# A change to a kernel

A Trainium2 kernel in Tile for eight cores. Each change is traced through the code before it is run; then its result is given, and at the end why.

## The inputs

From the reference program:

~~~python
D_MODEL = 1024
BATCH = 1
SEQ = 2048
DEPTH = 1
GRID_W = 64
CTX_LEN = 256
ROPE_THETA = 10000.0
Q_BLOCK = 128
EPS = 1e-6
MLA_HEADS = 6
MLA_NOPE = 64
MLA_ROPE = 32
MLA_V = 64
MLA_Q_RANK = 256
MLA_KV_RANK = 128
GQA_HEADS = 6
GQA_KV_HEADS = 2
GQA_HEAD_DIM = 64
CONV_WIDTH = 256
D_FF = 4 * D_MODEL
MLA_OUT = MLA_HEADS * MLA_V
GQA_OUT = GQA_HEADS * GQA_HEAD_DIM
MIX_WIDTH = MLA_OUT + GQA_OUT + CONV_WIDTH
GQA_KV_W = GQA_KV_HEADS * GQA_HEAD_DIM
KV_COLS = MLA_KV_RANK + MLA_ROPE + 2 * GQA_KV_W
Q_COLS = MLA_Q_RANK + GQA_HEADS * GQA_HEAD_DIM
IN_COLS = KV_COLS + Q_COLS + 3 * CONV_WIDTH
ALPHA = (2.0 * DEPTH) ** 0.25
BETA = (8.0 * DEPTH) ** -0.25
N_MOD = 6
kernel_name = "hybrid_mla_gqa_shortconv_dit_trunk"
_drawn_inputs = setup_float32
def setup_float32(seed: int = 0) -> dict:
    key = jax.random.key(0)
    ks = jax.random.split(key, 24)
    nrm = jax.random.normal
    f32 = jnp.float32
    d = D_MODEL
    return {
        "x": nrm(ks[0], (BATCH, SEQ, d), f32),
        "c": nrm(ks[1], (BATCH, d), f32),
        "ctx": nrm(ks[2], (BATCH, CTX_LEN, d), f32),
        "c_ctx": nrm(ks[3], (d,), f32),
        "w_ada": nrm(ks[4], (DEPTH, d, N_MOD * d), f32) * (0.5 * d ** -0.5),
        "b_ada": nrm(ks[5], (DEPTH, N_MOD * d), f32) * 0.01,
        "w_in": nrm(ks[6], (DEPTH, d, IN_COLS), f32) * d ** -0.5,
        "g_cq": 1.0 + 0.1 * nrm(ks[7], (DEPTH, MLA_Q_RANK), f32),
        "w_uq": nrm(ks[8], (DEPTH, MLA_Q_RANK, MLA_HEADS * (MLA_NOPE + MLA_ROPE)), f32) * MLA_Q_RANK ** -0.5,
        "g_ckv": 1.0 + 0.1 * nrm(ks[9], (DEPTH, MLA_KV_RANK), f32),
        "w_ukv": nrm(ks[10], (DEPTH, MLA_KV_RANK, MLA_HEADS * (MLA_NOPE + MLA_V)), f32) * MLA_KV_RANK ** -0.5,
        "g_qn": 1.0 + 0.1 * nrm(ks[11], (DEPTH, GQA_HEAD_DIM), f32),
        "g_kn": 1.0 + 0.1 * nrm(ks[12], (DEPTH, GQA_HEAD_DIM), f32),
        "w_conv": nrm(ks[13], (DEPTH, 3, CONV_WIDTH), f32) * 3.0 ** -0.5,
        "w_o": nrm(ks[14], (DEPTH, MIX_WIDTH, d), f32) * (BETA * MIX_WIDTH ** -0.5),
        "ln1_g": 1.0 + 0.1 * nrm(ks[15], (DEPTH, d), f32),
        "ln1_b": 0.02 * nrm(ks[16], (DEPTH, d), f32),
        "w_mlp1": nrm(ks[17], (DEPTH, d, D_FF), f32) * d ** -0.5,
        "w_mlp2": nrm(ks[18], (DEPTH, D_FF, d), f32) * (BETA * D_FF ** -0.5),
        "ln2_g": 1.0 + 0.1 * nrm(ks[19], (DEPTH, d), f32),
        "ln2_b": 0.02 * nrm(ks[20], (DEPTH, d), f32),
    }
def setup_float32(seed=0):
    import zlib
    import numpy as np
    out = dict(_drawn_inputs(seed))
    spreads = {}
    factors = {'ctx': 8.0,
     'c_ctx': 8.0,
     'b_ada': 6.302,
     'g_cq': 8.0,
     'w_uq': 7.373,
     'g_ckv': 8.0,
     'g_qn': 8.0,
     'g_kn': 8.0,
     'ln1_b': 2.875,
     'ln2_b': 2.957}
    for name, (base, spread) in spreads.items():
        noise = np.random.default_rng([zlib.crc32(name.encode()), seed]).standard_normal(out[name].shape)
        drawn = base * np.exp(spread * noise) if base else spread * noise
        out[name] = __import__('jax').numpy.asarray(drawn.astype(out[name].dtype))
    for name, factor in factors.items():
        out[name] = (out[name] * factor).astype(out[name].dtype)
    return out
def setup_inputs():
    return {k: jnp.asarray(v).astype(jnp.bfloat16) for k, v in setup_float32(0).items()}
~~~

## The kernel

This version passes the check below. Parts that the changes do not touch are left out, as marked.

~~~python
import numpy as np
import concourse.bass as bass
import concourse.tile as tile
from concourse import mybir
from concourse.libnrt import PhysicalAddress, get_dma_mask_from_physical, logical_to_physical_core_id
BF = mybir.dt.bfloat16
FH = mybir.dt.float16
F32 = mybir.dt.float32
ACT = mybir.ActivationFunctionType
ALU = mybir.AluOpType
AX = mybir.AxisListType
ALPHA = 2.0 ** 0.25
EPS = 1e-6
ET = mybir.EngineType
S = 2048
RG = [list(range(8))]
def input_shard_spec():
    ax = ("core_a", "core_b", "hbm")
    return {
        "x": (None, ax, None),
        "ctx": (None, ax, None),
        "c": (None, ax),
        "c_ctx": (ax,),
        "w_ada": (None, ax, None),
    }
def _tables():
    pos = np.arange(S)
    row, col = pos // 64, pos % 64
    def cs(dim):
        nf = dim // 4
        inv = 10000.0 ** (-np.arange(nf, dtype=np.float64) / nf)
        ang = np.concatenate([row[:, None] * inv, col[:, None] * inv], axis=-1)
        cos = np.repeat(np.cos(ang), 2, axis=1).T
        sin = np.repeat(np.sin(ang), 2, axis=1).T.copy()
        sin[0::2] *= -1.0
        return cos, sin
    c64, s64 = cs(64)
    c32, s32 = cs(32)
    g = np.stack([np.tile(c64, (2, 1)), np.tile(s64, (2, 1))], axis=1)
    m = np.stack([np.tile(c32, (4, 1)), np.tile(s32, (4, 1))], axis=1)
    return g.astype(np.float16), m.astype(np.float16)
def kernel(tc: tile.TileContext, ins: dict, outs: list) -> None:
# ... lines 43 to 58 left out
    with ExitStack() as es:
        cp = es.enter_context(tc.sbuf_pool(name="const", bufs=1))
        big = es.enter_context(tc.sbuf_pool(name="big", bufs=1))
        wk = es.enter_context(tc.sbuf_pool(name="wk", bufs=2))
        ps = es.enter_context(tc.psum_pool(name="ps", bufs=1))
        def S1(shape, dt=F32, name="s1"):
            return ps.tile(shape, dt, tag="s1", bufs=2, name=name)
        def S2(shape, dt=F32, name="s2"):
            return ps.tile(shape, dt, tag="s2", bufs=3, name=name)
        def PV(shape, dt=F32, name="pv"):
            return ps.tile(shape, dt, tag="pv", bufs=1, name=name)
        M1 = cp.tile([128, 8, 32], F32, name="M1")
        M2 = cp.tile([128, 8, 32], F32, name="M2")
        KG = big.tile([128, 2, 2304], FH, tag="KG", name="KG")
        KT2 = [big.tile([128, 3, 2304], FH, tag=f"B{i + 1}", name=f"KT{i}") for i in range(2)]
        VG = big.tile([128, 8, 2, 130], FH, tag="VG", name="VG")
        VM = big.tile([128, 8, 2, 390], FH, tag="C", name="VM")
        VCGr = big.tile([32, 8, 130], FH, tag="VCGr", name="VCGr")
        VCMr = big.tile([32, 8, 390], FH, tag="VCMr", name="VCMr")
        HB = cp.tile([128, 10, 4], FH, name="HB")
        man = ExitStack()
        man.enter_context(tc.manual_schedule(engines={ET.PE, ET.Activation, ET.DVE, ET.Pool, ET.SP}))
        ccr = cp.tile([128, 2], BF, name="ccr")
        wada = big.tile([128, 6144], BF, tag="wada", name="wada")
        cstt = cp.tile([128, 3, 128], FH, name="cstt")
        ident = cstt[:, 0, :]
        swp = cstt[:, 1, :]
        xin = big.tile([128, 2, 1024], BF, tag="xin", name="xin")
        zin = big.tile([32, 1024], BF, tag="KTs", name="zin")
        winA = big.tile([128, 8, 1056], BF, tag="A1", name="winA")
        winB = big.tile([128, 8, 768], BF, tag="A2", name="winB")
        winv = ins["w_in"][0].rearrange("(j p) c -> p j c", p=128)
        prA = cp.tile([48, 128], BF, name="prA")
        prC = cp.tile([5, 128], BF, name="prC")
        prB = cp.tile([22, 128], BF, name="prB")
        rg = cp.tile([128, 2, 256], FH, name="rg")
        rm = cp.tile([128, 2, 256], FH, name="rm")
        wukv = cp.tile([128, 768], BF, name="wukv")
        wuq = cp.tile([128, 2, 576], BF, name="wuq")
# ... lines 98 to 111 left out
        warm = cp.tile([128, 512], BF, name="warm")
        nc.vector.memset(warm[:], 1.0)
        epsc = cp.tile([128, 2], F32, name="epsc")
        nc.vector.memset(epsc[:, 0:1], EPS)
        nc.vector.memset(epsc[:, 1:2], EPS / ALPHA ** 2)
        onesf = cp.tile([128, 128], BF, name="onesf")
        nc.vector.memset(onesf[:], 1.0)
        bonesf = cp.tile([128, 128], BF, name="bonesf")
# ... lines 120 to 124 left out
        CC = ccs.enter_context(tc.collective(
            replica_groups=RG,
            shared_outs=[M1[:], M2[:], KG[0:64], KT2[0][0:96], KT2[1][0:96], VG[:], VM[:], VCGr[:], VCMr[:], HB[:]], sems=8))
        def send(k, dst, src, pat):
            return CC.remote_dma_broadcast_einops(dst, src, remote_sem=CC.sems[k], repeat=pat)
        def heat(n):
            w = PV([128, 512], name="wm")
            for _ in range(n):
                nc.tensor.matmul(w[:], lhsT=warm[:, 0:128], rhs=warm[:], start=True, stop=True)
        sc = cp.tile([128, 2], F32, name="sc")
# ... lines 135 to 137 left out
        sh = cp.tile([128, 2], FH, name="sh")
# ... lines 139 to 144 left out
        ads = cp.tile([128, 32], F32, name="ads")
# ... lines 146 to 159 left out
        identb = cp.tile([128, 128], BF, name="identb")
        nc.vector.tensor_copy(identb[:], ident)
        PAD16 = 33632256.0
        KTs = big.tile([96, 6, 288], FH, tag="KTs2", name="KTs")
        KGs = big.tile([64, 2, 288], FH, tag="KGs", name="KGs")
        VGs = big.tile([128, 2, 2, 65], FH, tag="VGs", name="VGs")
        VMs = big.tile([128, 2, 6, 65], FH, tag="VMs", name="VMs")
        VCGs = big.tile([32, 2, 65], FH, tag="VCGs", name="VCGs")
        VCMs = big.tile([32, 6, 65], FH, tag="VCMs", name="VCMs")
        QT = big.tile([128, 6, 256], FH, tag="QT", name="QT")
        QG = big.tile([128, 6, 256], FH, tag="QG", name="QG")
        AM = [cp.tile([128, 2, 128], FH, name=f"AM{i}") for i in range(2)]
# ... lines 172 to 179 left out
        def pad(e, K, r0):
            e.memset(K[r0:128].rearrange("p h c -> p (h c)").bitcast(F32), PAD16)
# ... lines 182 to 193 left out
        for j in range(8):
            nc.tensor.transpose(tpc[:, j, :], zin[:, j * 128:(j + 1) * 128], identb[0:32, 0:32])
        pps = PV([128, 64], BF, name="pps")
        nc.tensor.transpose(pps[:, 0:48], prA[:], identb[0:48, 0:48])
        pT = cp.tile([128, 48], F32, name="pT")
        nc.vector.tensor_copy(pT[:], pps[:, 0:48])
        bT = pT[:, 0:48]
        nc.vector.tensor_scalar(pT[:, 8:16], pT[:, 8:16], 1.0, None, op0=ALU.add)
        heat(7)
        ppc = PV([128, 64], BF, name="ppc")
        nc.tensor.transpose(ppc[:, 0:5], prC[:], identb[0:5, 0:5])
        pC = cp.tile([128, 5], F32, name="pC")
        gqs = cp.tile([128, 3], F32, name="gqs")
        Mx = cp.tile([128, 16, 2], F32, name="Mx")
        nc.vector.tensor_reduce(Mx[:].rearrange("p t c -> p (t c)"), M1[:].rearrange("p r f -> p f r"), AX.X, ALU.add)
        nc.vector.tensor_tensor(Mx[:], Mx[:], bT[:, 0:16].unsqueeze(2).to_broadcast([128, 16, 2]), op=ALU.add)
        uT = big.tile([128, 8, 288], FH, tag="uT", name="uT")
        ct = wk.tile([128, 8, 32], F32, tag="t1", name="ct")
        JO = [0, 4, 1, 5, 2, 6, 3, 7]
        for j in JO:
            tp = tps[j // 4]
            jj = j % 4
            if j < 4:
                nc.vector.tensor_scalar(uT[:, j, 0:256], tp[:, jj, :], Mx[:, 8 + j, 0:1], Mx[:, j, 0:1], op0=ALU.mult, op1=ALU.add)
            else:
                nc.scalar.activation(uT[:, j, 0:256], tp[:, jj, :], ACT.Identity, scale=Mx[:, 8 + j, 0:1], bias=Mx[:, j, 0:1])
            if j == 0:
                nc.vector.tensor_tensor(ct[:], tpc[:], Mx[:, 8:16, 1:2].to_broadcast([128, 8, 32]), op=ALU.mult)
                nc.vector.tensor_tensor(uT[:, :, 256:288], ct[:], Mx[:, 0:8, 1:2].to_broadcast([128, 8, 32]), op=ALU.add)
        def proj(ps_ap, c0, n, rows=288):
            for k, j in enumerate(JO):
                l = winA[:, j, c0:c0 + n] if c0 < 1056 else winB[:, j, c0 - 1056:c0 - 1056 + n]
                nc.tensor.matmul(ps_ap, lhsT=l, rhs=uT[:, j, 0:rows], start=(k == 0), stop=(k == 7))
        def square(pp, rows):
            sq = wk.tile([128, rows], BF, tag="sq", bufs=3, name="sq")
            nc.scalar.activation(sq[:], pp, ACT.Square)
            return sq
        def stat(sqs, onesm, rows, mk):
            st = mk([128, rows], name="st")
            for i, sq in enumerate(sqs):
                nc.tensor.matmul(st[:], lhsT=onesm, rhs=sq[:], start=(i == 0), stop=(i == len(sqs) - 1))
            return st
        def rstd(st, n, rows):
            r = wk.tile([128, rows], F32, tag="rstd", bufs=3, name="rstd")
            nc.scalar.activation(r[:], st[:], ACT.Ln, scale=1.0 / n, bias=epsc[:, 0:1])
            nc.scalar.activation(r[:], r[:], ACT.Exp, scale=-0.5)
            return r
        nc.vector.tensor_copy(pC[:], ppc[:, 0:5])
        nc.vector.tensor_scalar(gqs[:, 0:1], pC[:, 2:3], 0.125, None, op0=ALU.mult)
# ... lines 243 to 247 left out
        def vgt(t):
            nn = 128 if t < 2 else 32
            for j in range(8):
                nc.tensor.matmul(vg[0:nn, t, :], lhsT=uT[:, j, t * 128:t * 128 + nn], rhs=winA[:, j, 288:416], start=(j == 0), stop=(j == 7))
        def sendK(k, K, Ks):
            n1 = send(k, K[:, :, 0:2048].rearrange("p h (r c) -> p h r c", r=8), Ks[:, :, 0:256], "R p h f -> S p h R f")
            n2 = send(k, K[:, :, 2048:2304].rearrange("p h (r c) -> p h r c", r=8), Ks[:, :, 256:288], "R p h f -> S p h R f")
            CC.wait_inc(CC.sems[k], n1 + n2, acquire=[K])
        def sendV(k, V, Vs, VCr, VCs):
            n1 = send(k, V[:].rearrange("p r t c -> p r (t c)"), Vs[:].rearrange("p t h c -> p (t h c)"), "R p f -> S p R f")
            n2 = send(k, VCr[:], VCs[:].rearrange("p h c -> p (h c)"), "R p f -> S p R f")
            CC.wait_inc(CC.sems[k], n1 + n2, acquire=[V[:], VCr[:]])
        VCG = big.tile([128, 2, 130], FH, tag="VCG", name="VCG")
        VCM = big.tile([128, 2, 390], FH, tag="VCM", name="VCM")
# ... lines 262 to 265 left out
        def gq_proj(jj):
            if jj == 2:
                gqp[2] = S2([128, 256], name="gq2")[:]
            proj(gqp[jj], 672 + jj * 128, 128, rows=256)
            sqq.append(square(gqp[jj], 256))
        gqn = [None] * 3
        rq_ = [None] * 3
        def gq_fin(jj, st):
            rq_[jj] = rstd(st, 64, 256)
        def gq_nrm(jj):
            gqn[jj] = wk.tile([128, 256], FH, tag="gqn", bufs=2, name="gqn")
            nc.vector.scalar_tensor_tensor(gqn[jj][:], gqp[jj], gqs[:, 0:1], rq_[jj][:], op0=ALU.mult, op1=ALU.mult)
        def gq_rope(jj):
            rq = S2([128, 256], name="rq")
            nc.tensor.matmul(rq[:], lhsT=swp, rhs=gqn[jj][:], start=True, stop=True)
            t1 = wk.tile([128, 256], F32, tag="t1", name="t1")
            t2 = wk.tile([128, 256], F32, tag="t2", name="t2")
            nc.gpsimd.tensor_tensor(t1[:], gqn[jj][:], rg[:, 0, :], op=ALU.mult)
            nc.vector.tensor_tensor(t2[:], rq[:], rg[:, 1, :], op=ALU.mult)
            for i in range(2):
                q = slice(i * 64, i * 64 + 64)
                nc.vector.tensor_tensor(QG[0:64, jj * 2 + i, :], t1[q], t2[q], op=ALU.add)
        stg = stat([sqg], bonesf[:], 288, PV)
        r_g = rstd(stg, 64, 288)
        gq_proj(0)
        gkn = wk.tile([128, 288], FH, tag="gkn", bufs=1, name="gkn")
        nc.vector.scalar_tensor_tensor(gkn[:], gk[:], pC[:, 1:2], r_g[:], op0=ALU.mult, op1=ALU.mult)
        vgt(0)
        st0 = stat([sqq[0]], bonesf[:], 256, S2)
        rot = PV([128, 256], name="rot")
        nc.tensor.matmul(rot[:], lhsT=swp, rhs=gkn[:, 0:256], start=True, stop=True)
        t1 = wk.tile([128, 256], F32, tag="t1", name="t1")
        t2 = wk.tile([128, 256], F32, tag="t2", name="t2")
        nc.vector.tensor_tensor(t1[:], gkn[:, 0:256], rg[:, 0, :], op=ALU.mult)
        for h in range(2):
            nc.scalar.copy(KGs[0:64, h, 256:288], gkn[h * 64:h * 64 + 64, 256:288])
        gq_fin(0, st0)
        gq_proj(1)
        nc.vector.tensor_tensor(t2[:], rot[:], rg[:, 1, :], op=ALU.mult)
        for h in range(2):
            q = slice(h * 64, h * 64 + 64)
            nc.vector.tensor_tensor(KGs[0:64, h, 0:256], t1[q], t2[q], op=ALU.add)
        sendK(1, KG[0:64], KGs)
        nc.vector.memset(winB[0:1, 0, 0:2], 0.0)
# ... lines 310 to 312 left out
        vgt(2)
        st1 = stat([sqq[1]], bonesf[:], 256, PV)
        nc.scalar.copy(VCGs[:, :, 0:64], vg[0:32, 2, :].rearrange("p (h c) -> p h c", h=2))
        gq_fin(1, st1)
        nc.scalar.copy(VGs[:, :, :, 0:64], vg[:, 0:2, :].rearrange("p t (h c) -> p t h c", h=2))
        gq_rope(0)
# ... lines 319 to 333 left out
        ckn = big.tile([128, 288], FH, tag="ckn", name="ckn")
        nc.scalar.copy(ckn[:], ck[:])
        pk = wk.tile([128, 288], FH, tag="pk", bufs=1, name="pk")
        kps = wk.tile([96, 288], FH, tag="kps", bufs=1, name="kps")
        kpr = wk.tile([96, 288], FH, tag="kpr", bufs=1, name="kpr")
        wuv = wukv[:].rearrange("p (h c) -> p h c", c=128)[:, :, 64:128]
        cqn = big.tile([128, 2, 256], FH, tag="cqn", name="cqn")
        X = {}
        def m_stat():
            stc = stat([sqc], onesf[:], 288, PV)
            X["rc"] = rstd(stc, 128, 288)
        def m_kp():
            kp = S2([128, 288], name="kp")
            for jj in range(2):
                for a in range(4):
                    nc.tensor.matmul(kp[32 * a:32 * a + 32, :], lhsT=winA[:, 2 * a + jj, 128:160], rhs=uT[:, 2 * a + jj, 0:288], start=(jj == 0), stop=(jj == 1))
            nc.scalar.copy(pk[:], kp[:])
        def m_ckn():
            nc.vector.scalar_tensor_tensor(ckn[:], ckn[:], pC[:, 0:1], X["rc"][:], op0=ALU.mult, op1=ALU.mult)
        def m_kpr():
            rot2 = PV([128, 256], name="rot2")
            kp2 = S2([128, 288], name="kp2")
            nc.tensor.matmul(kp2[64:96, :], lhsT=cstt[:, 2, 0:32], rhs=pk[:], start=True, stop=True)
            nc.tensor.matmul(rot2[64:96, :], lhsT=cstt[:, 2, 32:64], rhs=pk[:, 0:256], start=True, stop=True)
            nc.scalar.copy(kps[64:96], kp2[64:96, :])
            u1 = wk.tile([96, 256], F32, tag="t1", name="u1")
            u2 = wk.tile([96, 256], F32, tag="t2", name="u2")
            nc.gpsimd.tensor_tensor(u1[64:96], kps[64:96, 0:256], rm[64:96, 0, :], op=ALU.mult)
            nc.vector.tensor_tensor(u2[64:96], rot2[64:96, :], rm[64:96, 1, :], op=ALU.mult)
            nc.vector.tensor_tensor(kpr[64:96, 0:256], u1[64:96], u2[64:96], op=ALU.add)
            nc.scalar.copy(kpr[64:96, 256:288], kps[64:96, 256:288])
        def m_kn(h):
            kn = S2([128, 288], name="kn")
            for a in range(2):
                c = (h + a) * 128
                nc.tensor.matmul(kn[64 * a:64 * a + 64, :], lhsT=wukv[:, c:c + 64], rhs=ckn[:], start=True, stop=True)
            for a in range(2):
                nc.scalar.copy(KTs[0:64, h + a, :], kn[64 * a:64 * a + 64, :])
        def m_pe(i):
            nc.scalar.copy(KTs[64:96, 3 * i:3 * i + 3, :], kpr[64:96, :].unsqueeze(1).to_broadcast([32, 3, 288]))
            sendK(3 + 2 * i, KT2[i][0:96], KTs[:, 3 * i:3 * i + 3, :])
        def m_vp(t):
            nn = 128 if t < 2 else 32
            vp = S2([128, 6, 64], name="vp")
            nc.tensor.matmul(vp[0:nn], lhsT=ckn[:, t * 128:t * 128 + nn], rhs=wuv, start=True, stop=True)
            nc.scalar.copy(VMs[:, t, :, 0:64] if t < 2 else VCMs[:, :, 0:64], vp[0:nn])
        def m_v():
            sendV(4, VM, VMs, VCMr, VCMs)
            for i in range(4):
                nc.sync.dma_start(VCM[32 * i:32 * i + 32, :, :], VCMr[:].rearrange("p (t i) c -> p t i c", i=4)[:, :, i, :])
        def q_cq(i):
            cqp[i] = S2([128, 256], name="cq")[:]
            proj(cqp[i], 416 + i * 128, 128, rows=256)
            X["sq%d" % i] = square(cqp[i], 256)
            nc.scalar.copy(cqn[:, i, :], cqp[i])
        def q_stat():
            stq = stat([X["sq0"], X["sq1"]], onesf[:], 256, PV)
            X["rq"] = rstd(stq, 256, 256)
        def q_cqn():
            for i in range(2):
                nc.vector.scalar_tensor_tensor(cqn[:, i, :], cqn[:, i, :], gqs[:, 1 + i:2 + i], X["rq"][:], op0=ALU.mult, op1=ALU.mult)
        mixT = big.tile([128, 8, 256], FH, tag="mixT", name="mixT")
        prx = big.tile([128, 2, 258], FH, name="prx")
        pr = prx[:, :, 1:257]
        cbs = big.tile([128, 2, 256], FH, name="cbs")
        chs = [None, None]
        def conv_a(j):
            a = S2([128, 256], name="cva")
            proj(a[:], 1056 + j * 128, 128, rows=256)
            chs[j] = wk.tile([128, 256], FH, tag="sq", bufs=3, name="chs")
            nc.scalar.copy(chs[j][:], a[:])
        def conv_b(j):
            a = S2([128, 256], name="cvc")
            proj(a[:], 1568 + j * 128, 128, rows=256)
            nc.scalar.copy(pr[:, j, :], a[:])
            nc.gpsimd.tensor_tensor(pr[:, j, :], pr[:, j, :], chs[j][:], op=ALU.mult)
        def conv_c(j):
            b = S2([128, 256], name="cvb")
            proj(b[:], 1312 + j * 128, 128, rows=256)
            nc.scalar.copy(cbs[:, j, :], b[:])
        def halo():
            hal = cp.tile([128, 2, 2], FH, name="hal")
            nc.gpsimd.tensor_copy(hal[:, 0, :], pr[:, :, 0])
            nc.gpsimd.tensor_copy(hal[:, 1, :], pr[:, :, 255])
            n = send(7, HB[:, 1:9, :], hal[:].rearrange("p a b -> p (a b)"), "R p f -> S p R f")
            CC.wait_inc(CC.sems[7], n, acquire=[HB[:]])
        ad2 = {}
        def ada2(q):
            if q == 0:
                ad2["p"] = S2([128, 32], name="adp2")
                ad2["s"] = cp.tile([128, 32], F32, name="ads2")
            for t in range(q * 16, q * 16 + 16):
                nc.tensor.matmul(ad2["p"][:, t:t + 1], lhsT=wada[:, 2048 + t * 128:2048 + (t + 1) * 128], rhs=sh[:, 0:1], start=True, stop=True)
            if q == 1:
                nc.scalar.copy(ad2["s"][:], ad2["p"][:])
                n = send(6, M2[:], ad2["s"][:], "R p f -> S p R f")
                CC.wait_inc(CC.sems[6], n, acquire=[M2[:]])
        def mq(h):
            qp = S2([128, 256], name="qp")
            for i in range(2):
                for a in range(2):
                    c = (h + a) * 96
                    nc.tensor.matmul(qp[64 * a:64 * a + 64, :], lhsT=wuq[:, i, c:c + 64], rhs=cqn[:, i, :], start=(i == 0), stop=(i == 1))
            for a in range(2):
                nc.scalar.copy(QT[0:64, h + a, :], qp[64 * a:64 * a + 64, :])
        qr = {}
        def mq_pe(h, nh):
            qp = S2([128, 256], name="qpe")
            for i in range(2):
                for a in range(nh):
                    c = (h + a) * 96 + 64
                    nc.tensor.matmul(qp[32 * a:32 * a + 32, :], lhsT=wuq[:, i, c:c + 32], rhs=cqn[:, i, :], start=(i == 0), stop=(i == 1))
            qr[h] = wk.tile([128, 256], FH, tag="gqn", bufs=2, name="qr")
            nc.scalar.copy(qr[h][0:32 * nh], qp[0:32 * nh, :])
        def mq_rope(h, nh):
            n = 32 * nh
            rq = S2([128, 256], name="rqm")
            nc.tensor.matmul(rq[0:n, :], lhsT=swp[0:n, 0:n], rhs=qr[h][0:n, :], start=True, stop=True)
            t1 = wk.tile([128, 256], F32, tag="t1", name="t1")
            t2 = wk.tile([128, 256], F32, tag="t2", name="t2")
            nc.gpsimd.tensor_tensor(t1[0:n], qr[h][0:n, :], rm[0:n, 0, :], op=ALU.mult)
            nc.vector.tensor_tensor(t2[0:n], rq[0:n, :], rm[0:n, 1, :], op=ALU.mult)
            for a in range(nh):
                r = slice(32 * a, 32 * a + 32)
                nc.gpsimd.tensor_tensor(QT[64:96, h + a, :], t1[r], t2[r], op=ALU.add)
        W = {}
        def load(nm, tag, shape, src):
            W[nm] = big.tile(shape, BF, tag=tag, name=nm)
            nc.sync.dma_start(W[nm][:], src)
        pB = cp.tile([128, 22], F32, name="pB")
        def params2():
            pps2 = S2([128, 64], BF, name="pps2")
            nc.tensor.transpose(pps2[:, 0:22], prB[:], identb[0:22, 0:22])
            nc.scalar.copy(pB[:], pps2[:, 0:22])
        Mv = cp.tile([128, 32], F32, name="Mv")
        uA = cp.tile([128, 8], F32, name="uA")
        uB = cp.tile([128, 8], F32, name="uB")
        Mvh = cp.tile([128, 32], FH, name="Mvh")
        def mods():
            nc.gpsimd.tensor_tensor(M2[:, 0:4], M2[:, 0:4], M2[:, 4:8], op=ALU.add)
            nc.gpsimd.tensor_tensor(M2[:, 0:2], M2[:, 0:2], M2[:, 2:4], op=ALU.add)
            nc.gpsimd.tensor_tensor(Mv[:], M2[:, 0], M2[:, 1], op=ALU.add)
            nc.gpsimd.tensor_tensor(Mv[:], Mv[:], pT[:, 16:48], op=ALU.add)
            nc.gpsimd.tensor_copy(Mvh[:, 8:32], Mv[:, 8:32])
            nc.gpsimd.tensor_scalar(Mvh[:, 0:8], Mv[:, 0:8], 1.0 / ALPHA, None, op0=ALU.mult)
            t14 = cp.tile([128, 8], F32, name="t14")
            nc.gpsimd.tensor_scalar(t14[:], Mv[:, 16:24], 1.0, None, op0=ALU.add)
            nc.gpsimd.tensor_tensor(uA[:], t14[:], pB[:, 6:14], op=ALU.mult)
            nc.gpsimd.tensor_tensor(uB[:], t14[:], pB[:, 14:22], op=ALU.mult)
            nc.gpsimd.tensor_tensor(uB[:], uB[:], Mv[:, 8:16], op=ALU.add)
        rows = {}
        mrow = nc.dram_tensor("mrow", [2, 1024], FH)
        def bcrow(i, ci, nm):
            rows[nm] = big.tile([128, 1024], FH, tag=nm, name=nm)
            nc.sync.dma_start(mrow[i, :].rearrange("(j p) -> p j", p=128), Mvh[:, ci * 8:ci * 8 + 8])
            nc.sync.dma_start(rows[nm][:], mrow[i, :].partition_broadcast(128))
        def conv_pool():
            nc.gpsimd.tensor_copy(prx[:, :, 0], HB[:, bass.ds(pidv, 1), 2:4].rearrange("p o c -> p (o c)"))
            nc.gpsimd.tensor_copy(prx[:, :, 257], HB[:, bass.ds(pidv + 2, 1), 0:2].rearrange("p o c -> p (o c)"))
            for j in range(2):
                acc = wk.tile([128, 256], F32, tag="t1", name="acc")
                tmp = wk.tile([128, 256], F32, tag="t2", name="tmp")
                nc.gpsimd.tensor_scalar(acc[:], prx[:, j, 0:256], pB[:, j:j + 1], None, op0=ALU.mult)
                for w in range(1, 3):
                    nc.gpsimd.tensor_scalar(tmp[:], prx[:, j, w:w + 256], pB[:, 2 * w + j:2 * w + j + 1], None, op0=ALU.mult)
                    nc.gpsimd.tensor_tensor(acc[:], acc[:], tmp[:], op=ALU.add)
                nc.gpsimd.tensor_tensor(mixT[:, 6 + j, :], acc[:], cbs[:, j, :], op=ALU.mult)
        def fold(eng, w, a, row):
            eng.tensor_tensor(w[:, a, :].bitcast(FH), w[:, a, :], rows[row][:], op=ALU.mult)
        def load_early():
            load("wo", "A2", [128, 8, 1024], ins["w_o"][0].rearrange("(j p) c -> p j c", p=128))
        def load_ln():
            W["lnr"] = big.tile([128, 4, 1024], BF, tag="VCMr", name="lnr")
            for i, nm in enumerate(["ln1_g", "ln1_b", "ln2_g", "ln2_b"]):
                nc.sync.dma_start(W["lnr"][:, i, :], ins[nm][0].partition_broadcast(128))
            for i in range(2):
                nc.gpsimd.tensor_scalar(W["lnr"][:, i, :].bitcast(FH), W["lnr"][:, i, :], ALPHA, None, op0=ALU.mult)
        T = {}
        def at(step, f, *args):
            T.setdefault(step, []).append((f, args))
# ... lines 514 to 533 left out
        for j in range(8):
            at(51, lambda j=j: fold(nc.gpsimd, W["wo"], j, "m2"))
        for j in range(6):
            at(52, lambda j=j: fold(nc.gpsimd, W["w2x"], j, "m5"))
# ... lines 538 to 542 left out
        O = big.tile([128, 2, 768], FH, tag="uT", name="O")
        order = list(range(6, 12)) + list(range(6))
        def hd(h):
            if h >= 6:
                g = h - 6
                return QG, g, KG, g // 3, 64, VG, VCG, g // 3
            return QT, h, KT2[h // 3], h % 3, 96, VM, VCM, h
        mxs = {}
        dq = []
        def p1_chunk(n):
            idx, c6 = divmod(n, 6)
            if idx >= 12:
                return
            Q, qi, K, ki, kd, _, _, _ = hd(order[idx])
            t, c = divmod(c6, 3)
            if c6 == 0:
                mxs[idx] = wk.tile([128, 2, 3], F32, tag="mx", bufs=3, name="mx")
            mx = mxs[idx]
            s = S1([128, 1024], name="s")
            l = Q[:, qi, t * 128:(t + 1) * 128]
            nc.tensor.matmul(s[:, 0:512], lhsT=l, rhs=K[:, ki, c * 768:c * 768 + 512], start=True, stop=True)
            nc.tensor.matmul(s[:, 512:768], lhsT=l, rhs=K[:, ki, c * 768 + 512:c * 768 + 768], start=True, stop=True)
            nc.vector.tensor_reduce(mx[:, t, c:c + 1], s[:, 0:768], AX.X, ALU.max)
            if idx == 11 and c == 2:
                A = AM[t]
                nm = wk.tile([128, 2], F32, tag="nm", bufs=3, name="nm")
                nc.vector.tensor_reduce(nm[:, 0:1], mx[:, t, :], AX.X, ALU.max, negate=True)
                nc.vector.tensor_scalar(A[:, t, 96:97], nm[:, 0:1], 0.0625, None, op0=ALU.mult)
                nc.vector.scalar_tensor_tensor(A[:, t, 97:98], nm[:, 0:1], 0.0625, A[:, t, 96:97], op0=ALU.mult, op1=ALU.subtract)
            elif c6 == 5:
                A = AM[0 if kd == 64 else 1]
                nm = wk.tile([128, 2], F32, tag="nm", bufs=3, name="nm")
                nc.vector.tensor_reduce(nm[:], mx[:], AX.X, ALU.max, negate=True)
                nc.vector.tensor_scalar(A[:, :, kd], nm[:], 0.0625, None, op0=ALU.mult)
                nc.vector.scalar_tensor_tensor(A[:, :, kd + 1], nm[:], 0.0625, A[:, :, kd], op0=ALU.mult, op1=ALU.subtract)
            elif dq:
                dq.pop(0)()
        def p1_fin(idx):
            if idx >= 12:
                return
            Q, qi, K, ki, kd, _, _, _ = hd(order[idx])
            A = AM[0 if kd == 64 else 1]
            mt = S2([128, 2, 128], name="mt")
            for t in range(2):
                nc.tensor.matmul(mt[:, t, :], lhsT=A[:, t, :], rhs=ident, start=True, stop=True)
            nc.scalar.copy(Q[kd:kd + 2, qi, :], mt[kd:kd + 2].rearrange("p t c -> p (t c)"))
        def p1_fin11(t):
            mt = S2([128, 128], name="mt")
            nc.tensor.matmul(mt[:], lhsT=AM[t][:, t, :], rhs=ident, start=True, stop=True)
            nc.scalar.copy(QT[96:98, order[11], t * 128:(t + 1) * 128], mt[96:98, :])
        LEAD = 9
        NS = 12
        Ps = {}
        pvs = {}
        def pv_group(idx, g):
# ... lines 598 to 602 left out
            P = Ps[idx]
            for e in range(2):
                kt = 2 * g + e
                v = V[:, kt // 2, kt % 2, vi * 65:vi * 65 + 65] if kt < 16 else VC[:, kt - 16, vi * 65:vi * 65 + 65]
                for t in range(2):
                    nc.tensor.matmul(pv[:, t, :], lhsT=P[:, kt, t * 128:(t + 1) * 128], rhs=v, start=(kt == 0 and t == 0), stop=(kt == 17), skip_group_check=True)
            if g == 8:
                pe = wk.tile([128, 2, 65], F32, tag="pe", name="pe")
                nc.scalar.copy(pe[:], pv[:])
                rc = wk.tile([128, 2], F32, tag="rc", name="rc")
                dq.append(lambda: nc.vector.reciprocal(rc[:], pe[:, :, 64]))
                def onorm():
                    for t in range(2):
                        nc.vector.tensor_scalar(O[:, t, h * 64:h * 64 + 64], pe[:, t, 0:64], rc[:, t:t + 1], None, op0=ALU.mult)
                dq.append(onorm)
        def tail_pair(j):
            tp = S2([128, 256], FH, name="tpo")
            for t in range(2):
                nc.tensor.transpose(tp[:, t * 128:(t + 1) * 128], O[:, t, j * 128:(j + 1) * 128], ident)
            nc.scalar.copy(mixT[:, j, :], tp[:])
        jorder = [6, 7, 3, 4, 5, 0, 1, 2]
        X["u2T"] = big.tile([128, 8, 256], FH, tag="KTs2", name="u2T")
        ys = []
        mvs = [wk.tile([128, 4], F32, tag="bmv", name="bmv") for t in range(2)]
        zns = [big.tile([128, 1024], FH, tag="zn%d" % t, name="zn") for t in range(2)]
        def y_new(t):
            ys.append(S1([128, 1024], name="y"))
        def y_part(t, c, k):
            cs_ = slice(c * 512, (c + 1) * 512)
            if k == 0:
                nc.tensor.matmul(ys[t][:, cs_], lhsT=identb[:], rhs=xin[:, t, cs_], start=True, stop=False)
            else:
                j = jorder[k - 1]
                nc.tensor.matmul(ys[t][:, cs_], lhsT=mixT[:, j, t * 128:(t + 1) * 128], rhs=W["wo"][:, j, cs_].bitcast(FH), start=False, stop=(k == 8))
        def stats(y, mv, st, ec):
            nc.vector.bn_aggr(mv[:, 0:2], st[:])
            nc.scalar.activation(mv[:, 2:3], mv[:, 1:2], ACT.Ln, bias=epsc[:, ec:ec + 1])
            nc.scalar.activation(mv[:, 3:4], mv[:, 2:3], ACT.Exp, scale=-0.5)
        def norm_v(t):
            for c in range(2):
                cs_ = slice(c * 512, (c + 1) * 512)
                nc.vector.tensor_scalar(zns[t][:, cs_], ys[t][:, cs_], mvs[t][:, 0:1], mvs[t][:, 3:4], op0=ALU.subtract, op1=ALU.mult)
        def norm(t, y, mv, dst):
            nc.vector.scalar_tensor_tensor(mv[:, 2:3], mv[:, 0:1], -1.0, mv[:, 3:4], op0=ALU.mult, op1=ALU.mult)
            nc.vector.tensor_scalar(dst[0], y[:, 0:512], mv[:, 0:1], mv[:, 3:4], op0=ALU.subtract, op1=ALU.mult)
            nc.scalar.activation(dst[1], y[:, 512:1024], ACT.Identity, scale=mv[:, 3:4], bias=mv[:, 2:3])
        def ustage(t, halves=(0, 1)):
            q = slice(t * 128, (t + 1) * 128)
            for half in halves:
                tp = S2([128, 4, 128], FH, name="tpu")
                for jj in range(4):
                    j = half * 4 + jj
                    nc.tensor.transpose(tp[:, jj, :], zns[t][:, j * 128:(j + 1) * 128], ident)
                for jj in range(4):
                    j = half * 4 + jj
                    if half:
                        nc.scalar.activation(X["u2T"][:, j, q], tp[:, jj, :], ACT.Identity, scale=uA[:, j:j + 1], bias=uB[:, j:j + 1])
                    else:
                        nc.vector.tensor_scalar(X["u2T"][:, j, q], tp[:, jj, :], uA[:, j:j + 1], uB[:, j:j + 1], op0=ALU.mult, op1=ALU.add)
        def axrow(t):
            nc.gpsimd.tensor_tensor(X["ax1"][:, t, :], zns[t][:], W["lnr"][:, 0, :].bitcast(FH), op=ALU.mult)
            nc.gpsimd.tensor_tensor(X["ax1"][:, t, :], X["ax1"][:, t, :], W["lnr"][:, 1, :].bitcast(FH), op=ALU.add)
        def mlp1(f, q0, qn):
            wt = W["w1q%d" % (f // 8)]
            fo = (f % 8) * 128
            hp = S2([128, 256], name="hp")
            for j in range(8):
                nc.tensor.matmul(hp[:, 0:qn], lhsT=wt[:, j, fo:fo + 128], rhs=X["u2T"][:, j, q0:q0 + qn], start=(j == 0), stop=(j == 7))
            rl = wk.tile([128, 256], BF, tag="rl", bufs=3, name="rl")
            nc.scalar.activation(rl[:, 0:qn], hp[:, 0:qn], ACT.Relu)
            if qn == 128 and q0 == 0 and f >= 2:
                nc.scalar.activation(X["rT"][f // 16][:, f % 16, 0:128], rl[:, 0:128], ACT.Square)
                return
            nc.vector.tensor_tensor(X["rT"][f // 16][:, f % 16, q0:q0 + qn], rl[:, 0:qn], rl[:, 0:qn], op=ALU.mult)
        def bns(t):
            st = wk.tile([128, 2, 6], F32, tag="bst", name="bst")
            for c in range(2):
                nc.vector.bn_stats(st[:, c, :], ys[t][:, c * 512:(c + 1) * 512])
            return st
        TS = [(t, i, list(range(4 * g, min(4 * g + 4, 18)))) for t in range(2) for i in (10, 11) for g in range(5)]
        def tail_step(n):
            if n >= len(TS):
                return
            t, i, kts = TS[n]
            Q, qi, K, ki, kd, _, _, _ = hd(order[i])
            if t == 0 and kts[0] == 0:
                Ps[i] = big.tile([128, 18, 256], FH, tag="P", bufs=2, name="P")
            s = S2([128, 4, 128], name="sT")
            for e, kt in enumerate(kts):
                nc.tensor.matmul(s[:, e, :], lhsT=K[:, ki, kt * 128:(kt + 1) * 128], rhs=Q[:, qi, t * 128:(t + 1) * 128], start=True, stop=True)
            nc.scalar.activation(Ps[i][:, kts[0]:kts[-1] + 1, t * 128:(t + 1) * 128], s[:, 0:len(kts), :], ACT.Exp)
        def tail_pv(n):
            if n < 0 or n >= len(TS):
                return
            t, i, kts = TS[n]
            h = order[i]
            _, _, _, _, _, V, VC, vi = hd(h)
            if kts[0] == 0:
                pvs[i] = PV([128, 65], name="pv")
            pv = pvs[i]
            for kt in kts:
                v = V[:, kt // 2, kt % 2, vi * 65:vi * 65 + 65] if kt < 16 else VC[:, kt - 16, vi * 65:vi * 65 + 65]
                nc.tensor.matmul(pv[:], lhsT=Ps[i][:, kt, t * 128:(t + 1) * 128], rhs=v, start=(kt == 0), stop=(kt == 17))
            if kts[-1] == 17:
                rc = wk.tile([128, 2], F32, tag="rc", name="rc")
                nc.vector.reciprocal(rc[:, 0:1], pv[:, 64:65])
                nc.vector.tensor_scalar(O[:, t, h * 64:h * 64 + 64], pv[:, 0:64], rc[:, 0:1], None, op0=ALU.mult)
        def tail_tile(j, t, cpy=nc.vector.tensor_copy):
            tp = S2([128, 128], FH, name="tpo")
            nc.tensor.transpose(tp[:], O[:, t, j * 128:(j + 1) * 128], ident)
            cpy(mixT[:, j, t * 128:(t + 1) * 128], tp[:])
        if True:
            PRO = {
# ... lines 716 to 731 left out
            for step in range(10 * 9 + 2):
# ... lines 733 to 735 left out
                if idx < 10:
                    h = order[idx]
                    Q, qi, K, ki, kd, _, _, _ = hd(h)
                    if g == 0:
                        Ps[idx] = big.tile([128, 18, 256], FH, tag="P", bufs=2, name="P")
                    s = S2([128, 2, 256], name="sT")
                    for e in range(2):
                        kt = 2 * g + e
                        nc.tensor.matmul(s[:, e, :], lhsT=K[:, ki, kt * 128:(kt + 1) * 128], rhs=Q[:, qi, :], start=True, stop=True)
                    nc.scalar.activation(Ps[idx][:, 2 * g:2 * g + 2, :], s[:], ACT.Exp)
                else:
                    tail_step(g)
                tgt = min(72, LEAD + ((step + 1) * 7) // 10)
                while done < tgt:
                    p1_chunk(done)
                    done += 1
                    if done % 6 == 0 and done < 72:
                        pend.append((done // 6 - 1, step + 3))
                while pend and pend[0][1] <= step:
                    p1_fin(pend.pop(0)[0])
                if step >= 2:
                    pidx, pg = divmod(step - 2, 9)
                    pv_group(pidx, pg)
                if g == 3 and idx >= 3 and idx % 2 == 1:
                    tail_pair(order[idx - 3] // 2)
            assert not pend, pend
            yq = [(t, c, k) for t in range(2) for k in range(8) for c in range(2)]
            for n in range(2, 22):
                tail_step(n)
                if n == 2:
                    y_new(0)
                    while dq:
                        dq.pop(0)()
                if n == 3:
                    p1_fin11(0)
                if n == 6:
                    p1_fin11(1)
                tail_pv(n - 2)
                if n == 3:
                    y_new(1)
                if n >= 3:
                    for _ in range(2):
                        if yq and (yq[0][0] == 0 or n >= 14):
                            y_part(*yq.pop(0))
                if n == 9:
                    tail_pair(order[8] // 2)
                if n == 13:
                    tail_tile(2, 0)
                if n == 14:
                    y_part(0, 0, 8)
                    y_part(0, 1, 8)
                    st0 = bns(0)
                    nc.vector.bn_aggr(mvs[0][:, 0:2], st0[:])
                if n == 17:
                    nc.scalar.activation(mvs[0][:, 2:3], mvs[0][:, 1:2], ACT.Ln, bias=epsc[:, 1:2])
                    nc.scalar.activation(mvs[0][:, 3:4], mvs[0][:, 2:3], ACT.Exp, scale=-0.5)
                    norm_v(0)
            while yq:
                y_part(*yq.pop(0))
        load("w1q2", "C", [128, 8, 1024], w1v[:, :, 2048:3072])
        load("w1q3", "B2", [128, 8, 1024], w1v[:, :, 3072:4096])
        X["ax1"] = big.tile([128, 2, 1024], FH, tag="QT", name="ax1")
        X["rT"] = [big.tile([128, 16, 256], BF, tag="P", bufs=2, name="rT") for _ in range(2)]
        ustage(0, (0,))
        tail_tile(2, 1, nc.scalar.copy)
        ustage(0, (1,))
        axrow(0)
        y_part(1, 0, 8)
        y_part(1, 1, 8)
        st1 = wk.tile([128, 2, 6], F32, tag="bst", name="bst")
        nc.vector.bn_stats(st1[:, 0, :], ys[1][:, 0:512])
        mlp1(0, 0, 128)
        nc.vector.bn_stats(st1[:, 1, :], ys[1][:, 512:1024])
        nc.vector.bn_aggr(mvs[1][:, 0:2], st1[:])
        mlp1(1, 0, 128)
        mlp1(2, 0, 128)
        nc.scalar.activation(mvs[1][:, 2:3], mvs[1][:, 1:2], ACT.Ln, bias=epsc[:, 1:2])
        nc.scalar.activation(mvs[1][:, 3:4], mvs[1][:, 2:3], ACT.Exp, scale=-0.5)
        mlp1(3, 0, 128)
        norm_v(1)
        for f in range(4, NS - 2):
            mlp1(f, 0, 128)
        ustage(1)
        for f in range(NS - 2, NS):
            mlp1(f, 0, 128)
        axrow(1)
        for f in range(NS):
            mlp1(f, 128, 128)
        w2m = [(W["w2x"], a) for a in range(6)] + [(W["w2k"], a) for a in range(4)]
        load("w2a", "A2", [128, 8, 1024], w2v[:, 10:18, :])
        w2m += [(W["w2a"], a) for a in range(8)]
        for f in range(NS, 32):
            mlp1(f, 0, 256)
            if f == NS:
# ... lines 830 to 837 left out
        OUTs = big.tile([128, 2, 1024], BF, tag="mixT", name="OUTs")
        OUTr = [big.tile([128, 8, 1024], BF, tag=g, name="OUTr") for g in ("C", "B2")]
        zf = big.tile([128, 1024], F32, tag="xin", name="zf")
        for t in range(2):
            y = S1([128, 1024], name="y2")
            st = wk.tile([128, 4, 6], F32, tag="bst", name="bst")
            mv = wk.tile([128, 4], F32, tag="bmv", name="bmv")
            for lo, hi in ((0, 512), (512, 768), (768, 1024)) if t else ((0, 512), (512, 1024)):
                cs_ = slice(lo, hi)
                res = t == 0 or lo == 0
                if not res:
                    nc.tensor.matmul(y[:, cs_], lhsT=ident, rhs=X["ax1"][:, t, cs_], start=True, stop=False)
                for f in range(32):
                    tl, a = w2m[f]
                    nc.tensor.matmul(y[:, cs_], lhsT=X["rT"][f // 16][:, f % 16, t * 128:(t + 1) * 128], rhs=tl[:, a, cs_].bitcast(FH), start=(res and f == 0), stop=(f == 31))
                if res:
                    nc.vector.tensor_tensor(zf[:, cs_], y[:, cs_], X["ax1"][:, t, cs_], op=ALU.add)
                for k in range(lo // 256, hi // 256):
                    kk = slice(k * 256, (k + 1) * 256)
                    nc.vector.bn_stats(st[:, k, :], zf[:, kk] if res else y[:, kk])
            nc.vector.bn_aggr(mv[:, 0:2], st[:])
            nc.scalar.activation(mv[:, 2:3], mv[:, 1:2], ACT.Ln, bias=epsc[:, 0:1])
            nc.scalar.activation(mv[:, 3:4], mv[:, 2:3], ACT.Exp, scale=-0.5)
            def zg(lo, hi):
                nc.vector.scalar_tensor_tensor(zf[:, lo:hi], zf[:, lo:hi], mv[:, 0:1], W["lnr"][:, 2, lo:hi], op0=ALU.subtract, op1=ALU.mult)
            def zo(lo, hi):
                nc.vector.scalar_tensor_tensor(OUTs[:, t, lo:hi], zf[:, lo:hi], mv[:, 3:4], W["lnr"][:, 3, lo:hi], op0=ALU.mult, op1=ALU.add)
            if t == 0:
                zg(0, 1024)
                zo(0, 1024)
            else:
                zg(0, 256)
                nc.gpsimd.tensor_scalar(mv[:, 2:3], mv[:, 0:1], mv[:, 3:4], -1.0, op0=ALU.mult, op1=ALU.mult)
                zo(0, 256)
                zh = zf[:, 512:1024].bitcast(FH)[:, 0:512]
                nc.scalar.activation(zh, y[:, 512:1024], ACT.Identity, scale=mv[:, 3:4], bias=mv[:, 2:3])
                zg(256, 512)
                zo(256, 512)
                for k in range(2):
                    kk, ck_ = slice(k * 256, k * 256 + 256), slice(512 + k * 256, 768 + k * 256)
                    nc.vector.tensor_tensor(zh[:, kk], zh[:, kk], W["lnr"][:, 2, ck_], op=ALU.mult)
                    nc.vector.tensor_tensor(OUTs[:, t, ck_], zh[:, kk], W["lnr"][:, 3, ck_], op=ALU.add)
            ov = out[0].rearrange("(r t p) d -> t p r d", t=2, p=128)
            if t == 1:
# ... lines 882 to 888 left out
        PC = [slice(256 * k, 256 * k + 256) for k in range(4)]
        with tc.collective(replica_groups=RG, shared_outs=[OUTr[1][:]], sems=4) as cl:
            for arm in tc.SwitchCoreId([ET.Pool, ET.SP, ET.Activation], n=128):
# ... lines 892 to 894 left out
                if rank:
                    mask = get_dma_mask_from_physical(arm.pa.phys, phys)
                    for c, cs_ in enumerate(PC):
                        cl.remote_dma(OUTr[1][:, rank, cs_], OUTs[:, 1, cs_], remote_sem=cl.sems[c], pid=pa.pnc, routing_id=pa.rid, dma_engine_mask=mask)
                else:
                    cl.wait_entry_barrier(synchronizes=())
                    tot = 0
                    for r in range(1, 8):
                        src = logical_to_physical_core_id(arm.logical + r, arm.node_id_4, trn_type="TRN2")
                        tot += bin(get_dma_mask_from_physical(src, phys)).count("1")
                    for c, cs_ in enumerate(PC):
                        cl.wait_inc(cl.sems[c], tot, acquire=[OUTr[1][:, 1:8, cs_]])
                        e = nc.sync if c % 2 else nc.scalar
                        e.dma_start(ov[1][:, 0, cs_], OUTs[:, 1, cs_])
                        nc.sync.dma_start(ov[1][0:64, 1:8, cs_], OUTr[1][0:64, 1:8, cs_])
                        nc.scalar.dma_start(ov[1][64:128, 1:8, cs_], OUTr[1][64:128, 1:8, cs_])
~~~

## The check

Each version is built for the chip and then run in the instruction-level simulator with its race detector on. The run must end, and the outputs must be finite and agree with the reference within bounds. A version can fail by a data race, a semaphore race, a deadlock, NaN or inf, wrong values, a read of memory that it has not written, or a refusal by the build. The simulator fills memory that was never written with NaN and refuses most reads of bytes that still belong to an earlier tile. Tile gives a tile its slot at its first write; tiles of one tag take their slots in the order in which the code first writes them, while other ready work may be reordered; a deadlock over slots is found when the kernel is built.

## Change 1, to the kernel above

~~~diff
--- before.py
+++ after.py
@@ -629,23 +629,10 @@
             ys.append(S1([128, 1024], name="y"))
         def y_part(t, c, k):
             cs_ = slice(c * 512, (c + 1) * 512)
-            if k == 0:
-                nc.tensor.matmul(ys[t][:, cs_], lhsT=identb[:], rhs=xin[:, t, cs_], start=True, stop=False)
-            else:
-                j = jorder[k - 1]
-                nc.tensor.matmul(ys[t][:, cs_], lhsT=mixT[:, j, t * 128:(t + 1) * 128], rhs=W["wo"][:, j, cs_].bitcast(FH), start=False, stop=(k == 8))
-        def stats(y, mv, st, ec):
-            nc.vector.bn_aggr(mv[:, 0:2], st[:])
-            nc.scalar.activation(mv[:, 2:3], mv[:, 1:2], ACT.Ln, bias=epsc[:, ec:ec + 1])
-            nc.scalar.activation(mv[:, 3:4], mv[:, 2:3], ACT.Exp, scale=-0.5)
+            j = jorder[k]
+            nc.tensor.matmul(ys[t][:, cs_], lhsT=mixT[:, j, t * 128:(t + 1) * 128], rhs=W["wo"][:, j, cs_].bitcast(FH), start=(k == 0), stop=(k == 7))
         def norm_v(t):
-            for c in range(2):
-                cs_ = slice(c * 512, (c + 1) * 512)
-                nc.vector.tensor_scalar(zns[t][:, cs_], ys[t][:, cs_], mvs[t][:, 0:1], mvs[t][:, 3:4], op0=ALU.subtract, op1=ALU.mult)
-        def norm(t, y, mv, dst):
-            nc.vector.scalar_tensor_tensor(mv[:, 2:3], mv[:, 0:1], -1.0, mv[:, 3:4], op0=ALU.mult, op1=ALU.mult)
-            nc.vector.tensor_scalar(dst[0], y[:, 0:512], mv[:, 0:1], mv[:, 3:4], op0=ALU.subtract, op1=ALU.mult)
-            nc.scalar.activation(dst[1], y[:, 512:1024], ACT.Identity, scale=mv[:, 3:4], bias=mv[:, 2:3])
+            nc.vector.tensor_scalar(zns[t][:], zns[t][:], mvs[t][:, 0:1], mvs[t][:, 3:4], op0=ALU.subtract, op1=ALU.mult)
         def ustage(t, halves=(0, 1)):
             q = slice(t * 128, (t + 1) * 128)
             for half in halves:
@@ -674,11 +661,10 @@
                 nc.scalar.activation(X["rT"][f // 16][:, f % 16, 0:128], rl[:, 0:128], ACT.Square)
                 return
             nc.vector.tensor_tensor(X["rT"][f // 16][:, f % 16, q0:q0 + qn], rl[:, 0:qn], rl[:, 0:qn], op=ALU.mult)
-        def bns(t):
-            st = wk.tile([128, 2, 6], F32, tag="bst", name="bst")
-            for c in range(2):
-                nc.vector.bn_stats(st[:, c, :], ys[t][:, c * 512:(c + 1) * 512])
-            return st
+        def zstat(t, c, st):
+            cs_ = slice(c * 512, (c + 1) * 512)
+            nc.vector.tensor_tensor(zns[t][:, cs_], ys[t][:, cs_], xin[:, t, cs_], op=ALU.add)
+            nc.vector.bn_stats(st[:, c, :], zns[t][:, cs_])
         TS = [(t, i, list(range(4 * g, min(4 * g + 4, 18)))) for t in range(2) for i in (10, 11) for g in range(5)]
         def tail_step(n):
             if n >= len(TS):
@@ -759,7 +745,7 @@
                 if g == 3 and idx >= 3 and idx % 2 == 1:
                     tail_pair(order[idx - 3] // 2)
             assert not pend, pend
-            yq = [(t, c, k) for t in range(2) for k in range(8) for c in range(2)]
+            yq = [(t, c, k) for t in range(2) for k in range(7) for c in range(2)]
             for n in range(2, 22):
                 tail_step(n)
                 if n == 2:
@@ -777,16 +763,19 @@
                     for _ in range(2):
                         if yq and (yq[0][0] == 0 or n >= 14):
                             y_part(*yq.pop(0))
-                if n == 9:
+                if n == 7:
                     tail_pair(order[8] // 2)
                 if n == 13:
                     tail_tile(2, 0)
                 if n == 14:
-                    y_part(0, 0, 8)
-                    y_part(0, 1, 8)
-                    st0 = bns(0)
+                    y_part(0, 0, 7)
+                    y_part(0, 1, 7)
+                    st0 = wk.tile([128, 2, 6], F32, tag="bst", name="bst")
+                    zstat(0, 0, st0)
+                if n == 16:
+                    zstat(0, 1, st0)
                     nc.vector.bn_aggr(mvs[0][:, 0:2], st0[:])
-                if n == 17:
+                if n == 19:
                     nc.scalar.activation(mvs[0][:, 2:3], mvs[0][:, 1:2], ACT.Ln, bias=epsc[:, 1:2])
                     nc.scalar.activation(mvs[0][:, 3:4], mvs[0][:, 2:3], ACT.Exp, scale=-0.5)
                     norm_v(0)
@@ -800,12 +789,12 @@
         tail_tile(2, 1, nc.scalar.copy)
         ustage(0, (1,))
         axrow(0)
-        y_part(1, 0, 8)
-        y_part(1, 1, 8)
+        y_part(1, 0, 7)
+        y_part(1, 1, 7)
         st1 = wk.tile([128, 2, 6], F32, tag="bst", name="bst")
-        nc.vector.bn_stats(st1[:, 0, :], ys[1][:, 0:512])
+        zstat(1, 0, st1)
         mlp1(0, 0, 128)
-        nc.vector.bn_stats(st1[:, 1, :], ys[1][:, 512:1024])
+        zstat(1, 1, st1)
         nc.vector.bn_aggr(mvs[1][:, 0:2], st1[:])
         mlp1(1, 0, 128)
         mlp1(2, 0, 128)
~~~

### Trace

1. The diff in order.
   - `y_part`: the identity matmul of `xin` is dropped; `j = jorder[k]`, with `start=(k == 0)` and `stop=(k == 7)`. Touches the `ys[t]` banks, `mixT`, `wo`.
   - `stats` and `norm` are removed. `norm_v` becomes one in-place `tensor_scalar` on `zns[t]`.
   - `bns` is replaced by `zstat(t, c, st)`: `zns = ys + xin`, then `bn_stats` of the fp16 half.
   - `yq` has k in range(7).
   - `tail_pair(order[8] // 2)` moves from n 9 to n 7.
   - At n 14 `st0` is made and `zstat(0,0)` runs; `zstat(0,1)` and `bn_aggr` run at n 16; Ln, Exp and `norm_v(0)` at n 19.
   - After the loop: `y_part(1, c, 7)` and `zstat(1, c, st1)`.

2. Accumulation groups. `jorder = [6, 7, 3, 4, 5, 0, 1, 2]`: k=0 is j 6, k=5 is j 0, k=6 is j 1, k=7 is j 2. All eight indices occur once, as the old k=1..8 did. Does a `start` erase another group? The y tile is [128,1024] F32, 4096 bytes, two banks, and `cs_` selects 512 fp32, one 2 KiB bank. The Trainium skill's PSUM page says `first_mm` clears the bits of the output's whole bank on the written quadrants. Each (t, c) has its own bank and one k=0 matmul, issued first, so nothing is cleared midway.

3. Trips of `yq`. t=0 has 14 items, two a step from n=3: n=3 takes k=0, n=6 takes k=3, n=9 takes k=6. Steps 10 to 13 pop nothing because `yq[0][0]` is 1 and n < 14. t=1 takes k=0 at n=14 and k=6 at n=20; at n=21 the list is empty. k=7 for t=0 comes explicitly at n=14, for t=1 after the loop. No item is lost or doubled.

4. Is mixT j=1 ready when k=6 reads it at n=9? At n=9 the pops precede the old place of `tail_pair`, so leaving it there would have put the read before the write in program order. The move to n=7 puts the transposes and the `nc.scalar.copy` before. It reads O of heads `order[8]`=2 and `order[9]`=3. Their PV finishes at step-2 = 80 and 89, and step reaches 91. Their `onorm` closures go through `dq`, and what is left in it is emptied at n=2. O is written before n=7.

5. The other mixT columns. j 3, 4, 5, 0 come from `tail_pair` at idx 3, 5, 7, 9 with g=3, all before n=3's reads. j=2, t=0: `tail_tile(2, 0)` at n=13; head 5 for t=0 ends in TS[9], handled by `tail_pv` at n=11. j=2, t=1: TS[19] at n=21, then `tail_tile(2, 1)`, then `y_part(1, c, 7)`. j=6 and 7 come from `conv_pool`, whose scheduling step is left out; they are now needed at n=3 and n=4 instead of n=4 and n=5. The new code only asks for them one trip sooner, and nothing printed between those trips supplies Pool with an input: at n=3 come `p1_fin11(0)` and a `tail_pv`, writing QT and pv.

6. Does `xin` still hold x when `zstat` reads it? The last read is now `zstat(1, 1, st1)`, after `mlp1(0, 0, 128)`. The tag's next printed tile is `zf = big.tile([128, 1024], F32, tag="xin")`, first written in the last output loop, later in program order. Between the old last read (t=1, k=0 at n=14) and the new one every line is printed, and none takes tag xin. The layout matches: `identb.T @ xin[:, t, cs_]` gave the same partition and columns that the add reads, and the identity product is exact for bf16.

7. Legality of the add. `tensor_tensor` on VectorE has in0 in PSUM fp32, in1 in SBUF bf16, output SBUF fp16. One PSUM input meets the PSUM page's limit of one. There is one SBUF tensor input, so the two-quadrant case does not arise. It is an elementwise add, not an accumulation into fp16. `bn_stats` then reads 512 fp16 elements, as many as before, and writes fp32 into `st[:, c, :]`, six wide.

8. In-place `norm_v`. Does a two-port mode corrupt it? The VectorE page warns of output partially overlapping input, where one port overwrites what the other has yet to read. Here output and input are the identical `zns[t][:]`, so each element is written only where that same element was read. Scalars `mvs[t][:, 0:1]` and `[:, 3:4]` are both F32. The same-engine dependency from the adds goes through tracked tiles, and Tile supplies the semaphores.

9. Statistics order. For t=0: `st0` half 0 at n=14, half 1 and `bn_aggr` at n=16, Ln and Exp at n=19, then `norm_v(0)`; `ustage(0, ...)` and `axrow(0)` follow the loop. For t=1: both halves precede `bn_aggr(mvs[1])`, then Ln and Exp after `mlp1(2)`, then `norm_v(1)`, then `ustage(1)`. The name `st0` is rebound at n=14 before its use at n=16. Its earlier use as a PSUM statistic has ended.

10. Slots and cycles. `bst` has two buffers: st0, st1, then the final st tiles, in the same first-write order as before. `bmv` order is unchanged. S1 holds y(0) and y(1); they now free after `zstat`, earlier in the flow than after `norm_v`. `zn0` is first written at n=14 rather than 17; its printed tag has no other user. S2 at n=7: `s` from `tail_step`, then `tpo`, freed by an ACT copy that waits only on PE. At n=16 DVE first runs the reciprocal and scale of TS[14], freeing the one PV slot before `zstat(0,1)`, so the PV tile at n=17 waits on nothing later. The Ln at n=19 waits on `bn_aggr` of n=16. No wait points forward.

11. Numbers. The residual is rounded to fp16 before normalising. x is about unit normal. The branch passes a w_o scaled by MIX_WIDTH ** -0.5 and a gate, so the sum lies far below 65504. Rounding near 2^-11 relative is the size that the old fp16 normalised output already had. Mean and variance come from the same rounded values, and the epsilon `EPS / ALPHA ** 2` still fits, since the sum is the same x + branch/ALPHA.

12. Removed names. `stats`, `norm` and `bns` have no remaining printed caller; some later lines are left out and cannot be checked.

13. Weighing. No suspicion led to a fault. The riskiest new access is the read of mixT j=1 at n=9, closed by `if n == 7: tail_pair(order[8] // 2)` after the `dq` drain at n=2. Next is the late read of `xin`, closed by `zf` being first written only in the final loop. The forecast is a pass, with small doubt from left-out lines and from precision.

Verdict before the run: it passes the check (chance of passing: 90 in 100).

### Result

The version passed the check.

## Why change 1 passed

A near version read memory that it had not written, or went out of bounds:

~~~text
concourse.bass_interp.WorkerFailure: Worker process crashed during simulation: 1 (exit code 1), 2 (exit code 1), 3 (exit code 1), 4 (exit code 1), 5 (exit code 1), 6 (exit code 1), 7 (exit code 1), 8 (exit code 1)
Worker 1 raised RuntimeError: Attempt to read data for sbuf tensor mixT_453 (id: 79) accessed memory that's uninitialized
(The other workers' errors are in this exception's `raised`, and on stderr.)
~~~

From that version to this one:

~~~diff
--- before.py
+++ after.py
@@ -764,5 +764,5 @@
                         if yq and (yq[0][0] == 0 or n >= 14):
                             y_part(*yq.pop(0))
-                if n == 9:
+                if n == 7:
                     tail_pair(order[8] // 2)
                 if n == 13:
~~~

The change drops the identity matmul, so every `mixT` read in `y_part` comes one k earlier. For t=0, `yq` pops two items a trip from n=3, so k=6 falls at n=9, and `jorder[6]` is 1. The only printed writer of `mixT[:, 1, :]` is `tail_pair(order[8] // 2)`, since `order[8]` is 2. That call stands after the pops in the loop body. Left at `if n == 9:`, it would follow both j=1 reads in the code.

The near version did exactly that and stopped on `mixT_453` accessing memory "that's uninitialized". The message names no column, but the versions differ in that one line alone, it places only the write of j=1, and the version with it at n=7 passed, so the refused read is the t=0 read of j=1. Tile's dependencies follow the accesses as the code traces them, so a read traced before its writer gets no wait for it.

With `if n == 7:` the copy is traced two trips before the reads. Its own sources are ready: heads 2 and 3 end their PV at `step - 2` values 80 and 89, and n=2 drains whatever `p1_chunk` has left in `dq`, so both heads' `onorm` writes of `O` are traced by then. In the earlier kernel j=1 was k=7, read at n=10, so `n == 9` was early enough there.

The trace in hindsight. Step 4 decided it: it named the j=1 read at n=9, saw that the pops precede the old call, and closed it with the move to n=7. Step 5 rested partly on left-out lines, the scheduling of `conv_pool` for j 6 and 7, and step 4 on the partly printed `pv_group`. The pass settles, for the simulator, step 5's doubt about reads at n=3 and n=4, the slot order of step 10, the unseen callers of step 12 and the fp16 residual of step 11 within the check's bounds. Behaviour on a chip is not run.

To carry over. When an item is removed from the front of a paced queue of matmuls, recompute the trip of each later read and check that the call writing its operand is still traced before it, including the order inside one loop body.
